# A change to a kernel

A Trainium2 kernel in raw Bass. Each change is traced through the code before it is run; then its result is given, and at the end why.

## The inputs

From the reference program:

~~~python
D_MODEL = 1024
BATCH = 1
SEQ = 512
DEPTH = 2
N_MIXERS = 2
D_FF = 4 * D_MODEL
RMS_EPS = 1e-6
NEG_INF = -1e30
GDN_HEADS = D_MODEL // 128
GDN_DK = 128
GDN_DV = 128
GDN_CONV = 5
GDN_CHUNK = 64
GDN_QKV = GDN_HEADS * (2 * GDN_DK + GDN_DV)
GDN_IN = GDN_QKV + GDN_HEADS * GDN_DV + 4 * GDN_HEADS
DSWA_CONFIGS = ((128, 1), (512, 4), (2048, 16))
DSWA_HEADS_PER_GROUP = 6
DSWA_HEAD_DIM = 64
DSWA_HEADS = len(DSWA_CONFIGS) * DSWA_HEADS_PER_GROUP
DSWA_WIDTH = DSWA_HEADS * DSWA_HEAD_DIM
REL_BUCKETS = 32
REL_MAX_DIST = 1024
N_LAYERS_A = (DEPTH + 1) // 2
N_LAYERS_B = DEPTH // 2
CTX_LEN = 256
GRID_W = 64
N_EVEN = (DEPTH + 1) // 2
N_ODD = DEPTH // 2
EPS = 1e-6
D_FOURIER = D_MODEL // 2
N_FOURIER_GROUPS = 4
FOURIER_GROUP_DIM = D_FOURIER // N_FOURIER_GROUPS
D_HYENA = D_MODEL // 2
HYENA_EMB_DIM = 33
HYENA_BANDS = (HYENA_EMB_DIM - 1) // 2
HYENA_FILTER_WIDTH = 64
HYENA_TARGET = 1e-2
HYENA_FAST_DECAY_PCT = 0.3
HYENA_SLOW_DECAY_PCT = 1.5
MLA_HEADS = 16
def setup_inputs(seed=0):
    out = dict(first_inputs(seed))
    for name, value in second_inputs(seed + 1).items():
        if name != "x":
            out[name + "_2"] = value
    return out
def setup_inputs(seed=0):
    import zlib
    import numpy as np
    out = dict(_drawn_inputs(seed))
    spreads = {}
    factors = {'norm_mix': 2.884,
     'norm_final': 2.813,
     'rel_bias': 7.22,
     'gdn_norm_w': 4.082,
     'ctx_2': 14.773,
     'norm1_2': 8.0,
     'norm2_2': 55.784,
     'b_mod_2': 3.84,
     'ffn_conv_b_2': 200.0,
     'hy_conv_b_2': 30.902,
     'hy_filt_b1_2': 8.0,
     'hy_filt_b2_2': 6.175,
     'hy_filt_b3_2': 5.754,
     'hy_freq_2': 8.0,
     'mla_q_a_norm_2': 200.0,
     'mla_kv_a_norm_2': 200.0,
     'mla_q_norm_2': 200.0,
     'mla_k_norm_2': 200.0,
     'norm_mlp': 5.451}
    for name, (base, spread) in spreads.items():
        noise = np.random.default_rng([zlib.crc32(name.encode()), seed]).standard_normal(out[name].shape)
        drawn = base * np.exp(spread * noise) if base else spread * noise
        out[name] = __import__('jax').numpy.asarray(drawn.astype(out[name].dtype))
    for name, factor in factors.items():
        out[name] = (out[name] * factor).astype(out[name].dtype)
    return out
~~~

## The kernel

This version passes the check below. Parts that the changes do not touch are left out, as marked.

~~~python
# ... lines 1 to 5 stand in the diff
F32 = mybir.dt.float32
F32R = mybir.dt.float32r
ALU = mybir.AluOpType
ACT = mybir.ActivationFunctionType
AX = mybir.AxisListType.X
P = 128
T = 512
TC = 256
# ... lines 14 to 22 left out
SMALL, LEVELS = 32, 5
# ... lines 24 to 30 left out
FDT = FD // P
HEADS, NOPE, ROPE, VD = 16, 64, 32, 64
QK = NOPE + ROPE
QR, KR = 256, 128
# ... lines 35 to 63 left out
class Gemm:
    def __init__(self, ap, by, kt, width=P, nt=KD, whole=None):
# ... lines 66 to 73 left out
        self.c0 = self.s0 = 0
        self.tiles = self.count
# ... lines 76 to 82 stand in the diff
        c = s = 0
        for g in gemms:
# ... lines 85 to 87 left out
        for g, after in zip(gemms, gemms[1:]):
# ... lines 89 to 93 left out
        self.block, self.next_sem = None, self.STAGE_SEMS
# ... lines 95 to 97 left out
        self.ps = [ctx.enter_context(nc.psum_tensor(f"bank{i}", [P, 512], F32)) for i in range(8)]
# ... lines 99 to 106 left out
    def stage(self, name, *signals, joined=False):
        nc = self.nc
        sems = [self.open_sems.enter_context(nc.semaphore(f"{name}_{s}", num=self.next_sem + k))
                for k, s in enumerate(signals)]
        self.next_sem += len(sems)
        if self.block is None:
            self.block = self.open_block.enter_context(nc.Block(name))
        yield (self.block, *sems)
        if not joined:
            self.open_block.close()
            self.block = None
            nc.all_engine_barrier(sems_to_clear=range(self.STAGE_SEMS, max(self.STAGE_SEMS + 1, self.next_sem)))
            self.open_sems.close()
            self.next_sem = self.STAGE_SEMS
# ... lines 121 to 152 left out
    def raw_chunk(self, eng, g, at, turn, per_turn=RING):
# ... lines 154 to 214 left out
    def parts(self, pe, g, n, at, k=None):
        pe.wait_ge(self.low_ready, n + (g.s0 + 1))
        return self.halves_of(g, at, k)
    def halves_of(self, g, at, k=None):
        return [t[:, (g.s0 + at) % SPLIT, 0:g.floats].rearrange("p (k m) -> p k m", k=k or g.kt) for t in (self.high, self.low)]
    def plain_chunk(self, pe, g, at, turn, per_turn=RING):
# ... lines 221 to 318 left out
class Norm:
# ... lines 320 to 322 left out
    behind = None
    def __init__(self, core, streams, squares=None):
        self.core, self.streams, self.to = core, streams, squares
    def signals(self, sems):
        self.squared, self.added, self.summed, self.rooted, self.scaled, self.rounded, self.parts_ready, self.order = sems
# ... lines 328 to 340 left out
    def take_root(self, act, s, n):
        act.wait_ge(self.summed, s + 1)
        act.activation(self.core.rstd[:, s, 0:n], self.core.ps[6 + s][:, 0:n], ACT.Sqrt, scale=1.0 / D,
                       bias=self.core.eps[:, 0:1]).then_inc(self.rooted, 1)
# ... lines 345 to 348 left out
    def roots(self, act):
# ... lines 350 to 373 left out
    def sums(self, dve, order):
        HALF = self.HALF
        for s, (x, out, n, gain, shift, parts) in enumerate(self.streams):
            sq = self.square_of(out)
# ... lines 378 to 380 left out
    def scale(self, dve, order):
        core, done = self.core, 0
# ... lines 383 to 385 left out
        before = None
# ... lines 387 to 398 left out
class LateNorm(Norm):
    late = True
    arrived = None
    behind = None
    def __init__(self, core, streams, shifts=()):
        self.core, self.streams, self.shifts = core, streams, shifts
        self.single = int(len(streams) == 1)
    def shift_parts(self, s):
        x, sq, n, gain, parts = self.streams[-1]
# ... lines 408 to 411 left out
        for s, (x, sq, n, gain, parts) in enumerate(self.streams):
# ... lines 413 to 424 left out
        for x, sq, n, gain, parts in self.streams:
# ... lines 426 to 429 left out
        for s, (x, sq, n, gain, parts) in enumerate(self.streams):
            self.take_root(act, s, n)
    def tensor(self, pe):
        for s, (x, sq, n, gain, parts) in enumerate(self.streams):
# ... lines 434 to 437 left out
        for s, (x, sq, n, gain, parts) in enumerate(self.streams):
# ... lines 439 to 449 left out
        for s, (x, sq, n, gain, parts) in enumerate(self.streams):
            dve.wait_ge(self.squared, s + 1)
            self.add_squares(order, dve, sq)
        for s, (x, sq, n, gain, parts) in enumerate(self.streams):
# ... lines 454 to 463 left out
    def normed(self, dve):
        x, sq, n, gain, parts = self.streams[0]
# ... lines 466 to 473 left out
    def __init__(self, core, name, g, streams, ctx, begun=0, spare=None, both=None):
        self.core, self.g, self.streams = core, g, streams
# ... lines 476 to 486 left out
        for (src, x, tokens, gate), lo in zip(self.streams, self.starts):
# ... lines 488 to 494 left out
        core, g = self.core, self.g
# ... lines 496 to 515 left out
        core, g, NT, KC = self.core, self.g, self.nt, self.kc
# ... lines 517 to 558 left out
        for (src, x, tokens, gate), lo in zip(self.streams, self.starts):
# ... lines 560 to 566 left out
        core, g, NT = self.core, self.g, self.nt
# ... lines 568 to 585 left out
def residual_gemm_stage(core, name, g, streams, joined=False):
# ... lines 587 to 608 left out
def mlp_stage(core, name, up, down, gain, behind, among=None, joined=False):
    LAST = 2
    with ExitStack() as ctx:
        both = [core.sb(f"{name}_down_{part}", [P, 2, down.kc, T], ctx, F32R) for part in ("high", "low")]
# ... lines 613 to 616 left out
        norm.behind = behind
# ... lines 618 to 690 left out
        self.core, self.wab, self.tri, self.eye, self.gates, self.conv, self.pick, self.gain = core, wab, tri, eye, gates, conv, pick, gain
        NC = self.NC
        self.ab = core.sb("ab", [P, NCH, 2 * NC], ctx)
        self.u, self.neg, self.e, self.w1, self.ln, self.last = [core.sb("gates_" + n, [P, NCH, 2 * NC], ctx)
                                                                 for n in ("u", "abs", "exp", "one_plus", "ln", "last")]
# ... lines 696 to 700 left out
        at = NCH * 2 * NC
# ... lines 702 to 767 left out
        ab, u, neg, e, w1, ln, last = self.ab, self.u, self.neg, self.e, self.w1, self.ln, self.last
# ... lines 769 to 966 left out
        self.core, self.g, self.silu, self.columns = core, g, silu, columns
# ... lines 968 to 1028 left out
    at = lambda c: slice(c * CH, (c + 1) * CH)
# ... lines 1030 to 1046 left out
        R, vn, vs, S = sb("R", [P, T]), sb("v_new", [P, T]), sb("v_rest", [P, T]), sb("S", [P, G4, DK])
        out = sb("o", [P, 2, T])
        o_sums_of, o_inv = sb("o_square_sums", [P, 2, NCH]), sb("o_inverse", [P, 2, NCH])
        ps = core.ps
# ... lines 1051 to 1630 left out
                def gate(p):
                    for hh in range(2):
                        dve.wait_ge(o_turned, 2 * p + hh + 1)
                        dve.scalar_tensor_tensor(out=gate_z[:, 2 * p + hh, :], in0=ps[hh][:, :], scalar=gain, in1=gate_z[:, 2 * p + hh, :],
                                                 op0=ALU.mult, op1=ALU.mult).then_inc(h_ready, 1)
# ... lines 1636 to 1699 left out
        self.core, self.bias0, self.bias12 = core, bias0, bias12
# ... lines 1701 to 1707 left out
        self.loaded, self.spread, self.masked, self.stored, self.laid = sems
# ... lines 1709 to 1792 left out
        ps = core.ps
# ... lines 1794 to 1990 left out
        self.scale = core.sb(f"mod{layer}_gain", [P, 2, 2, KD])
# ... lines 1992 to 1995 left out
    def gate(self, half, s):
        return self.raw[:, s, (half * 3 + 2) * KD:(half * 3 + 3) * KD]
# ... lines 1998 to 2011 left out
BOTH = T + TC
BLOCKS = BOTH // P
# ... lines 2014 to 2033 left out
        self.core, self.a, self.sn, self.w4 = core, a, sn, w4
# ... lines 2035 to 2040 left out
        self.loaded, self.sums, self.reduced, self.sines, self.order = sems
# ... lines 2042 to 2059 left out
        bias, freq = self.core.params("filt", layer, 1)[0:rows], self.core.params("filt", 3, 1)[0:rows]
# ... lines 2061 to 2117 left out
        ps = core.ps
# ... lines 2119 to 2254 left out
    bias = core.params("hy_cb")
# ... lines 2256 to 2308 left out
    bias = core.params("hy_bias")
# ... lines 2310 to 2320 left out
        ps = core.ps
# ... lines 2322 to 2495 left out
def ffn_stage(core, layer, up, down, mod, with_ctx, behind, joined=False):
# ... lines 2497 to 2501 left out
    bias = core.params("ffn_cb", layer * FDT, FDT)
# ... lines 2503 to 2505 left out
    with ExitStack() as ctx:
# ... lines 2507 to 2511 left out
        norm.behind = behind
# ... lines 2513 to 2518 left out
        with core.stage(f"ffn{layer}", "gate_drained", "value_drained", "convolved", "silued", "hidden_ready", "dve_order", "loop_order",
# ... lines 2520 to 2558 left out
            def _(dve):
# ... lines 2560 to 2565 left out
                def pair(m, o, j):
# ... lines 2567 to 2581 left out
                    gate = [acc[:, j % 2, col0[s]:col0[s] + tokens[s]] for s in streams]
# ... lines 2583 to 2609 left out
        self.core, self.g, self.pairs, self.wide = core, g, pairs, wide
# ... lines 2611 to 2620 left out
        ps = core.ps
        last = 6 + (self.FIRST - 1) % 2
# ... lines 2623 to 2702 left out
        last = self.multiply(pe, self.a(j), self.S3, False)
# ... lines 2704 to 2796 left out
def ffn_seven_stage(core, up, down, mod, pick, behind):
# ... lines 2798 to 2804 left out
    bias = core.params("ffn_cb", FDT, FDT)
    gain, move = mod.gain(1, 0), mod.shift(1, 0)
    banks = [core.ps[0:RING], core.ps[RING:RING + 2]]
    with ExitStack() as ctx:
# ... lines 2809 to 2811 left out
        norm.behind = behind
# ... lines 2813 to 2830 left out
        with core.stage("ffn1", *names, *SevenProducts.SIGNALS, *Norm.SIGNALS, *RowsGemm.SIGNALS) as (block, *sems):
# ... lines 2832 to 2911 left out
            def _(act):
# ... lines 2913 to 2930 left out
                def gate(j):
                    act.wait_ge(conv_sums, j + 1)
                    act.activation(GATE[:, :], GATE[:, :], ACT.Silu).then_inc(gated, 1)
# ... lines 2934 to 3118 left out
class HeadConstants:
    WIDTHS = dict(sum_nope=2 * 32, sum_rope=32, spread_nope=2 * P, spread_rope=P, repeat=P, repeat_swapped=P)
    COLS = sum(WIDTHS.values())
    @classmethod
# ... lines 3123 to 3128 stand in the diff
        sb = lambda name, shape: core.sb("mla_" + name, shape, ctx)
        rope = sb("rope", [P, 2, T])
# ... lines 3131 to 3133 left out
        kv_high, qa_high = core.sb("kv_latent_high", [P, BOTH], ctx, F32R), core.sb("q_latent_high", [P, 2, T], ctx, F32R)
        qa, ckv = kn[:, 5:7, 0:T], kn[:, 7, :]
        sq_pe, sq_q = inv_k[0:ROPE, :], sb("query_squares", [P, 6, T])
        by_token, std, spare = sb("token_std", [P, 2 * BLOCKS]), kr[:, 0:2, :], sq_q[:, :, :].rearrange("p a t -> p (a t)")
        sq, weighed = spare[:, 0:3 * BOTH].rearrange("p (k t) -> p k t", k=3), spare[:, 3 * BOTH:4 * BOTH]
        ps = core.ps
        def const(name, x=0, width=P):
            lo = HeadConstants.at(name) + x * width
            return consts[:, lo:lo + width]
# ... lines 3143 to 3146 left out
        rotary_key = at[0:ROPE, 3, :]
# ... lines 3148 to 3152 left out
        key_pieces = [("k", kind, s, lo, width) for kind in range(3) for lo, width in SPANS for s in range(QUADS)]
        query_pieces = [("q", kind, s, 0, T) for half in range(2) for kind in range(3) for s in (2 * half, 2 * half + 1)]
        BY_KIND, BY_HALF = len(key_pieces) // 3, len(query_pieces) // 2
        LAST_KEYS = len(key_pieces) - QUADS
# ... lines 3157 to 3169 stand in the diff
                else:
                    core.tile_sums(eng, g, 0)
            @block.sync
            def _(sp):
                for dst, src in ((rope, "rope"), (consts, "head_consts")):
                    sp.dma_start(whole(dst), a[src]).then_inc(loaded, 16)
# ... lines 3176 to 3193 stand in the diff
                        pe.wait_ge(values_kept, n - 3)
                    b, half = n // 2, n % 2
# ... lines 3196 to 3209 stand in the diff
                    for (lo, width), bank in zip(SPANS, (ps[p % 2], ps[2 + p % 2])):
                        last = core.product(pe, bank[:, 0:width], (wh[:, p, :], wl[:, p, :]),
                                            (kv_high[:, lo:lo + width], kv_low[:, lo:lo + width]), True, True)
                    last.then_inc(key_sums if p < 7 else core.chunk_done, 1)
                pe.wait_ge(key_rotated, 1)
                pe.wait_ge(key_squared, 8)
                for (lo, width), bank in zip(SPANS, KEY_SUMS):
                    for x in range(2):
                        for s in range(QUADS):
                            pe.matmul(strip(bank, s)[:, 0:width], const("sum_nope", x, 32), sq_k(2 * s + x, lo, width), start=x == 0, stop=False)
                    for s in range(QUADS):
                        last = pe.matmul(strip(bank, s)[:, 0:width], core.ones[0:ROPE, 0:32], sq_pe[:, lo:lo + width], start=False, stop=True)
                last.then_inc(key_normed, 1)
                def project(t):
                    wh, wl = core.parts(pe, g, 1 + t, 1 + t)
                    z = sum(sum(b) for b in BESIDE[:t])
# ... lines 3226 to 3232 stand in the diff
                            pe.wait_ge(q_rotated, t)
                        for kk in range(2):
                            last = core.product(pe, ps[x][:, :], (wh[:, kk * 4 + x, :], wl[:, kk * 4 + x, :]),
                                                (qa_high[:, kk, :], qa_low[:, kk, :]), kk == 0, kk == 1)
                        last.then_inc(q_sums if x < 3 else core.chunk_done, 1)
# ... lines 3238 to 3240 left out
                def sum_queries(half):
                    pe.wait_ge(q_squared, 2 * half + 2)
                    if half == 0:
                        pe.wait_ge(key_rooted, 1)
# ... lines 3245 to 3248 left out
                    last.then_inc(q_normed, 1)
                def spread_pieces(lo_z, hi_z):
                    for z in range(lo_z, hi_z):
                        who, kind, s, lo, width = PIECES[z]
                        if z == 0:
                            pe.wait_ge(key_inverted, 1)
                        if PIECES[z] == query_pieces[0]:
                            pe.wait_ge(q_inverted, 1)
                        if PIECES[z] == query_pieces[BY_HALF]:
                            pe.wait_ge(q_inverted, 2)
                        if z >= 3:
                            pe.wait_ge(scaled, z - 2)
                        pick = const("spread_nope", kind) if kind < 2 else const("spread_rope")
                        inv = inv_k if who == "k" else inv_q
                        pe.matmul(SPREAD[z % 3][:, 0:width], strip(pick, s), strip(inv, s)[:, lo:lo + width], start=True, stop=True) \
                          .then_inc(spread, 1)
# ... lines 3265 to 3269 left out
                sum_queries(1)
                spread_pieces(LAST_KEYS + BY_HALF, len(PIECES))
# ... lines 3272 to 3298 stand in the diff
                    else:
                        core.tile_sums(act, g_v, 0)
                    act.activation(v[:, n // 2, n % 2 * 512:(n % 2 + 1) * 512], ps[n % 4][:, :], ACT.Copy,
                                   scale=by_token[:, n // 2 * 2:n // 2 * 2 + 1]).then_inc(values_kept, 1)
                for p in range(8):
                    act.wait_ge(key_kept, p + 1)
                    for lo, width in SPANS:
                        last = act.activation(sq_k(p, lo, width), kn[:, p, lo:lo + width], ACT.Square)
                    last.then_inc(key_squared, 1)
                core.split_high(act, g, 2, 2, 0)
                act.wait_ge(key_normed, 1)
                for (lo, width), bank in zip(SPANS, KEY_SUMS):
                    last = act.activation(inv_k[:, lo:lo + width], bank[:, 0:width], ACT.Sqrt, scale=1.0 / QK, bias=core.eps[:, 0:1])
                last.then_inc(key_rooted, 1)
                for t in range(QUADS):
                    if t == 2:
                        act.wait_ge(q_normed, 1)
                    for x in range(3):
                        act.wait_ge(q_sums, 3 * t + x + 1)
                        square = act.activation(sq_q[:, t % 2 * 3 + x, :], ps[x][:, :], ACT.Square)
                        if x < 2:
                            act.activation(qn[:, 2 * t + x, :], ps[x][:, :], ACT.Copy).then_inc(q_copied, 1)
                        else:
                            square.then_inc(q_squared, 1)
# ... lines 3323 to 3326 left out
                    if t % 2:
                        rows = slice(64 * (t // 2), 64 * (t // 2) + 64)
                        act.wait_ge(q_normed, t // 2 + 1)
                        act.activation(inv_q[rows, :], QUERY_SUMS[rows, :], ACT.Sqrt, scale=1.0 / QK, bias=core.eps[rows, 0:1]).then_inc(q_rooted, 1)
            @block.vector
# ... lines 3332 to 3356 stand in the diff
                dve.tensor_tensor(key_rope[:, 0:T], key_rope[:, 0:T], partner[:, :], ALU.add).then_inc(key_rotated, 1)
# ... lines 3358 to 3364 stand in the diff
                dve.reciprocal(inv_k[:, :], inv_k[:, :]).then_inc(key_inverted, 1)
                dve.wait_ge(key_kept, 8)
                dve.wait_ge(key_rotated, 1)
                def rotate(t):
                    dve.wait_ge(q_squared, t + 1)
                    o.add(dve.scalar_tensor_tensor(out=qr[:, t, :], in0=ps[2][:, :], scalar=gain["q_r"], in1=cos, op0=ALU.mult, op1=ALU.mult))
                    core.tile_sums(dve, g, 1 + t)
                    dve.scalar_tensor_tensor(out=partner[:, :], in0=ps[3][:, :], scalar=gain["q_sw"], in1=sin, op0=ALU.mult, op1=ALU.mult) \
                       .then_inc(q_rotated, 1)
                    dve.wait_ge(q_rotated, t + 1)
                    o(dve.tensor_tensor(qr[:, t, :], qr[:, t, :], partner[:, :], ALU.add))
                def scale_pieces(lo_z, hi_z):
                    for z in range(lo_z, hi_z):
                        who, kind, s, lo, width = PIECES[z]
                        dve.wait_ge(spread, z + 1)
# ... lines 3380 to 3386 left out
                        ins.then_inc(scaled, 1)
                def invert_queries(half):
                    rows = slice(64 * half, 64 * half + 64)
                    dve.wait_ge(q_rooted, half + 1)
                    dve.reciprocal(inv_q[rows, :], inv_q[rows, :]).then_inc(q_inverted, 1)
# ... lines 3392 to 3397 left out
                scale_pieces(2 * BY_KIND, LAST_KEYS + BY_HALF)
                rotate(3)
# ... lines 3400 to 3406 stand in the diff
    HIGHS = 3
    TILES = HEADS // 2
    HALF = BLOCKS // 2
    RING_EXPS = 2 * BLOCKS
    flat = spare.rearrange("p a t -> p (a t)")
    IN_SPARE = flat.shape[1] // T
    with ExitStack() as ctx:
# ... lines 3414 to 3418 left out
        q_rounded, k_rounded = q_heads[0:QK + 1], k_heads[0:QK + 1]
        q_rest, k_rest = [core.sb("attend_rest_" + name, [QK, 2, n], ctx, F32R) for name, n in (("q", T), ("k", BOTH))]
        neg = sb("neg_max", [P, QB, QK + 1])
# ... lines 3422 to 3424 left out
        ps = core.ps
# ... lines 3426 to 3432 left out
        both = [t[:, 1:HIGHS, :].rearrange("p b t -> p (b t)")[:, 0:2 * T].rearrange("p (b k t) -> p b k t", b=2, k=1) for t in (k_heads, q_heads)]
        rows = RowsGemm(core, "mla_out", g_out, [(tiles_of(qn), core.x, T, gate)], ctx, begun=2, both=both)
        with core.stage("mla_attend", *names, *RowsGemm.SIGNALS, joined=True) as (block, staged0, staged1, prepared, rounded, q_rest_ready, k_rest_ready, score_sums, maxed, rows_turned, row_ready,
                                                  t_sums, exped, added, weighed, totalled, inverted, o_ready, dve_order, *sems):
# ... lines 3437 to 3442 left out
            @block.sync
            def _(sp):
# ... lines 3445 to 3450 stand in the diff
                    for dst, plain, turned in ((qs, qn, qr), (ks, kn, kr)):
                        sp.dma_start(dst[0:NOPE, s, :], plain[NOPE * two:NOPE * two + NOPE, n // 2, :]).then_inc(staged[s], 16)
                        sp.dma_start(dst[NOPE:QK, s, :], turned[ROPE * four:ROPE * four + ROPE, n // 4, :]).then_inc(staged[s], 16)
                core.stream_weights(sp, g_out.c0 + g_out.count)
            @block.gpsimd
            def _(pool):
                def rest(n):
                    pool.wait_ge(rounded, n + 1)
                    if n >= 2:
# ... lines 3460 to 3465 stand in the diff
                        rest(n + 1)
                    for x in range(1, BLOCKS):
# ... lines 3468 to 3472 left out
                        first = exps(n, 0) if x == 1 else total[:, n % 2, :]
                        pool.tensor_tensor(total[:, n % 2, :], first, exps(n, x), ALU.add).then_inc(added, 1)
# ... lines 3475 to 3481 stand in the diff
                        if n:
# ... lines 3483 to 3485 left out
                    for part, (lo, width) in enumerate(KEY_BANKS):
                        last = pe.matmul(ps[2 * (x % 2) + part][:, 0:width], q_rounded[0:QK, n % HIGHS, x * P:(x + 1) * P],
                                         k_rounded[0:QK, n % HIGHS, lo:lo + width], start=True, stop=True)
# ... lines 3489 to 3494 left out
                def exact(n, x):
# ... lines 3496 to 3501 left out
                    pe.matmul(bank, k_rest[:, r, at], q_rounded[0:QK, h, :], start=True, stop=False)
# ... lines 3503 to 3508 stand in the diff
                    if x == 0 and p:
# ... lines 3510 to 3513 left out
                    last.then_inc(weighed, 1)
# ... lines 3515 to 3536 left out
                def freed(pe, b):
# ... lines 3538 to 3540 left out
                    elif b < 6:
                        pe.wait_ge(exped, HEADS * BLOCKS)
# ... lines 3543 to 3546 left out
            def _(act):
# ... lines 3548 to 3553 left out
                def row(n):
                    act.wait_ge(rows_turned, n + 1)
                    act.activation(q_rounded[ROW:ROW + 1, n % HIGHS, :], ps[0][ROW:ROW + 1, :], ACT.Copy).then_inc(row_ready, 1)
                def exponential(n, x):
                    act.wait_ge(t_sums, n * BLOCKS + x + 1)
                    if n >= 2:
# ... lines 3560 to 3572 stand in the diff
                            round_head(n + 1, k_rounded, ks).then_inc(rounded, 1)
                        if x == QB and n < HEADS:
                            row(n)
                        if n == HEADS and x == 1:
                            act.wait_ge(t_sums, (HEADS - 1) * BLOCKS)
                            rows.begin_high(act, o_ready)
                rows.scalar(act, lambda: act.wait_ge(o_ready, TILES))
# ... lines 3580 to 3587 stand in the diff
                    dve.reciprocal(inverse, SUMS[:, :]).then_inc(inverted, 1)
                    dve.wait_ge(inverted, p + 1)
                    dve.wait_ge(weighed, (p + 1) * BLOCKS)
                    dve.tensor_tensor(qn[:, p, :], WEIGHED[:, :], inverse, ALU.mult).then_inc(o_ready, 1)
                for n in range(HEADS):
# ... lines 3593 to 3648 left out
def gdn_constants():
# ... lines 3650 to 3654 left out
    joined = [(r // (2 << l) == c // (2 << l)) & (late(l) != (c // (1 << l) % 2 == 1)) for l in range(LEVELS)]
# ... lines 3656 to 3678 left out
def spread(table):
# ... lines 3680 to 3726 left out
def pick_constants():
    pick = np.zeros((P, 4, P), np.float32)
# ... lines 3729 to 3742 left out
def program(nc, a, out):
    with ExitStack() as ctx:
        gemm = {name: Gemm(a[name], *cut) for name, *cut in GEMMS}
        core = Core(nc, ctx, list(gemm.values()))
        x = core.x = core.sb("x", [P, KD, T])
        core.rstd = core.sb("rstd", [P, 2, T])
        core.ones, core.ident, core.eps = core.sb("ones", [P, P]), core.sb("ident", [P, P]), core.sb("eps", [P, 1])
        par = core.sb("params", [P, PARAM_COLS])
        core.params = lambda name, lo=0, n=None: par[:, PARAM_AT[name] + lo:PARAM_AT[name] + (PARAMS[name] if n is None else lo + n)]
        pick = core.sb("pick", [P, 4, P])
        mod_columns = core.sb("mod_columns", [P, 2 * 2 * 6 * KD])
        stored = ctx.enter_context(nc.semaphore("stored"))
        with ExitStack() as out_of_gdn:
# ... lines 3756 to 3775 left out
            behind = residual_gemm_stage(core, "gdn_out", gemm["gdn_out"], [(tiles_of(gate_z), x, T, None)], joined=True)
        behind = mlp_stage(core, "mlp0", gemm["mlp0_up"], gemm["mlp0_down"], core.params("mlp", 0, 8), behind, joined=True)
        with ExitStack() as win:
# ... lines 3779 to 3788 left out
            behind = residual_gemm_stage(core, "window_out", gemm["dswa_out"], [(tiles_of(qkv), x, T, None)], joined=True)
        xc = core.xc = core.sb("ctx", [P, KD, TC])
# ... lines 3791 to 3793 left out
        mod = [Modulation(core, layer) for layer in range(2)]
        modulation_stage(core, mod_columns, mod)
        with ExitStack() as mix:
# ... lines 3797 to 3812 left out
            behind = residual_gemm_stage(core, "mixer_out", gemm["fh_out"], [(tiles_of(core.h), x, T, mod[0].gate(0, 0)),
                                                                             (tiles_of(core.hc, 0, TC), xc, TC, mod[0].gate(0, 1))], joined=True)
        behind = ffn_stage(core, 0, gemm["ffn0_up"], gemm["ffn0_down"], mod[0], True, behind, joined=True)
        with ExitStack() as mla:
            at = core.sb("mla_latents", [P, 4, BOTH], mla)
            with ExitStack() as inner:
                parts = [core.halves("mla_in", T, inner), core.halves("mla_in_ctx", TC + 2, inner)]
                h, hc = core.sb("mla_h", [P, KD, T], inner), core.sb("mla_h_ctx", [P, KD, TC], inner)
                norm = LateNorm(core, [(x, h, T, mod[1].gain(0, 0), parts[0]), (xc, hc, TC, mod[1].gain(0, 1), parts[1])],
                                [mod[1].shift(0, s) for s in range(2)])
                norm.behind = behind
                mla_in_stage(core, gemm["mla_in"], norm, parts, at, core.sb("mla_shift", [P, gemm["mla_in"].tiles, 2], inner))
            qn, kn = core.sb("mla_q_plain", [P, HEADS // 2, T], mla), core.sb("mla_k_plain", [P, HEADS // 2, BOTH], mla)
            qr, kr = core.sb("mla_q_turned", [P, HEADS // 4, T], mla), core.sb("mla_k_turned", [P, HEADS // 4, BOTH], mla)
# ... lines 3827 to 3834 stand in the diff
            def _(sp):
                sp.dma_start(out, x[:, :, :]).then_inc(stored, 16)
                sp.wait_ge(stored, 16)
GEMMS = (("gdn_in", "tiles", KD), ("mod", "plain", 2), ("gdn_out", "rows", 1), ("mlp0_up", "tiles", KD), ("mlp0_down", "rows", 1),
         ("dswa_in", "tiles", KD), ("dswa_out", "rows", 1), ("mlp1_up", "tiles", KD), ("mlp1_down", "rows", 1),
         ("fh_in", "tiles", KD), ("fh_out", "rows", 2, P, KD // 2), ("ffn0_up", "tiles", KD),
         ("ffn0_down", "rows", 2, P, KD // 2), ("mla_in", "tiles", KD), ("mla_v", "plain", KD),
         ("mla_qk", "tiles", KD), ("mla_out", "rows", 1), ("ffn1_up", "tiles", KD, P, KD, 2 * SevenProducts.FIRST), ("ffn1_down", "rows", 1))
def arrays_of(a):
# ... lines 3844 to 3850 left out
    return dict(
# ... lines 3852 to 3860 left out
        mod=np.concatenate([lay_chunks(a["w_mod_2"][layer], 2, 4 * P) for layer in range(2)]),
# ... lines 3862 to 3867 left out
        mla_v=np.ascontiguousarray(ukv.reshape(KR, HEADS, NOPE + VD)[:, :, NOPE:]).reshape(1, P, HEADS * VD),
        mla_out=lay_rows_chunks(a["mla_w_o_2"][0]),
# ... lines 3870 to 3880 left out
~~~

## The check

Each version is built for the chip and then run in the instruction-level simulator with its race detector on. The run must end, and the outputs must be finite and agree with the reference within bounds. A version can fail by a data race, a semaphore race, a deadlock, NaN or inf, wrong values, a read of memory that it has not written, or a refusal by the build. The simulator fills memory that was never written with NaN and refuses most reads of bytes that still belong to an earlier tile. The race detector takes semaphore waits and drains, with what follows from them, as order. Queue order serves between TensorE's matmuls and transposes, except in the row-tile case below; on another engine it does not order a compute instruction's write after an earlier compute instruction's read, whatever the distance. It also counts as data races, when nothing orders them, two engines on one PSUM bank and 32-partition quadrant, reads included; two matmuls from different row tiles of one tiling mode into one bank and quadrant; and two Pool instructions in which different Q7 cores both read or both write the same 16 partitions, the cores being counted from each operand's start partition. A wait on an engine's compute instruction covers its earlier compute instructions. Most reads of SBUF or PSUM bytes last written under another tensor's name are refused, padding included.

## Change 1, to the kernel above

~~~diff
--- before.py
+++ after.py
@@ -1,5 +1,6 @@
 from contextlib import ExitStack, contextmanager
 import math
+from typing import NamedTuple
 import numpy as np
 import concourse.bass as bass
 from concourse import mybir
@@ -76,7 +77,7 @@
         self.per = RING
         self.next, self.ahead = None, 0
 class Core:
-    STAGE_SEMS = 170
+    STAGE_SEMS = 166
     def __init__(self, nc, ctx, gemms):
         self.nc, self.ctx = nc, ctx
         self.gemms = gemms
@@ -3123,6 +3124,11 @@
     def at(cls, name):
         names = list(cls.WIDTHS)
         return sum(cls.WIDTHS[n] for n in names[:names.index(name)])
+class HeadsReady(NamedTuple):
+    scaled: object
+    first_half: int
+    all_heads: int
+    q_normed: object
 def mla_heads_stage(core, a, g_v, g, at, qa_low, kv_low, v, qn, qr, kn, kr):
     QUADS = HEADS // 4
     with ExitStack() as ctx:
@@ -3157,13 +3163,18 @@
         PIECES = key_pieces[:LAST_KEYS] + query_pieces[:BY_HALF] + key_pieces[LAST_KEYS:] + query_pieces[BY_HALF:]
         BESIDE = ((), (2, 2, 2, 2), (0, 2, 3, 3), (2, 3, 3, 2))
         assert sum(sum(b) for b in BESIDE) == LAST_KEYS + BY_HALF
-        names = ("kv_squared", "q_latent_squared", "kv_weighed", "token_sums", "kv_sums", "q_latent_sums", "token_rooted", "kv_rooted",
-                 "q_latent_rooted", "token_inverted", "kv_ready", "kv_rounded", "kv_rest", "qa_ready", "qa_rounded", "qa_rest", "value_sums", "values_kept", "latent_order", "loaded", "key_turned", "key_rotated", "key_sums", "key_squared", "key_kept", "key_normed", "key_rooted", "key_inverted",
-                 "q_sums", "q_copied", "q_squared", "q_rotated", "q_normed", "q_rooted", "q_inverted", "spread", "scaled", "dve_order")
-        with core.stage("mla_heads", *names) as (block, kv_squared, q_latent_squared, kv_weighed, token_sums, kv_sums, q_latent_sums, token_rooted, kv_rooted,
-                                                 q_latent_rooted, token_inverted, kv_ready, kv_rounded, kv_rest, qa_ready, qa_rounded, qa_rest, value_sums, values_kept, latent_order, loaded, key_turned, key_rotated, key_sums, key_squared, key_kept, key_normed, key_rooted,
-                                              key_inverted, q_sums, q_copied, q_squared, q_rotated, q_normed, q_rooted, q_inverted, spread,
-                                              scaled, dve_order):
+        KV_SQUARED, Q_LATENT_SQUARED, TOKEN_ROOTED, KV_ROOTED, Q_LATENT_ROOTED = range(1, 6)
+        KV_WEIGHED, TOKEN_INVERTED, KV_READY, KV_ROUNDED, QA_READY, QA_ROUNDED = range(1, 7)
+        TOKEN_SUMS, KV_SUMS, Q_LATENT_SUMS, KEY_TURNED = range(1, 5)
+        KV_REST, QA_REST = range(1, 3)
+        names = ("roots", "latents", "latent_sums", "latent_rests", "value_sums", "values_kept", "latent_order", "loaded",
+                 "key_rotated", "key_sums", "key_squared", "key_kept", "key_normed", "key_rooted", "key_inverted", "q_sums",
+                 "q_copied", "q_squared", "q_rotated", "q_normed", "q_rooted", "q_inverted", "spread", "scaled",
+                 "dve_order")
+        with core.stage("mla_heads", *names, joined=True) as (block, roots, latents, latent_sums, latent_rests, value_sums, values_kept, latent_order, loaded,
+                                                              key_rotated, key_sums, key_squared, key_kept, key_normed, key_rooted, key_inverted, q_sums,
+                                                              q_copied, q_squared, q_rotated, q_normed, q_rooted, q_inverted, spread, scaled,
+                                                              dve_order):
             def wait_key(eng, p):
                 if p < 7:
                     eng.wait_ge(key_sums, p + 1)
@@ -3176,18 +3187,18 @@
                 core.stream_weights(sp, g.c0 + g.count)
             @block.tensor
             def _(pe):
-                pe.wait_ge(kv_squared, 1)
+                pe.wait_ge(roots, KV_SQUARED)
                 for b in range(BLOCKS):
                     last = pe.matmul(ps[7][:, 2 * b:2 * b + 2], sq[:, 2, b * P:(b + 1) * P], core.ones[:, 0:2], start=True, stop=True)
-                last.then_inc(token_sums, 1)
+                last.then_inc(latent_sums, 1)
                 for (lo, width), bank in zip(SPANS, (ps[4], ps[5])):
                     last = pe.matmul(bank[:, 0:width], core.ones[:, :], sq[:, 2, lo:lo + width], start=True, stop=True)
-                last.then_inc(kv_sums, 1)
-                pe.wait_ge(q_latent_squared, 1)
+                last.then_inc(latent_sums, 1)
+                pe.wait_ge(roots, Q_LATENT_SQUARED)
                 for k in range(2):
                     last = pe.matmul(ps[6][:, :], core.ones[:, :], sq[:, k, 0:T], start=k == 0, stop=k == 1)
-                last.then_inc(q_latent_sums, 1)
-                pe.wait_ge(kv_weighed, 1)
+                last.then_inc(latent_sums, 1)
+                pe.wait_ge(latents, KV_WEIGHED)
                 w = core.raw_chunk(pe, g_v, 0, 0)
                 for n in range(2 * BLOCKS):
                     if n >= 4:
@@ -3196,14 +3207,14 @@
                     last = pe.matmul(ps[n % 4][:, :], weighed[:, b * P:(b + 1) * P], w[:, half * 512:(half + 1) * 512], start=True, stop=True)
                     last.then_inc(value_sums if n < 2 * BLOCKS - 1 else core.chunk_done, 1)
                 pe.wait_ge(loaded, 32)
-                pe.wait_ge(kv_rooted, 1)
-                pe.wait_ge(q_latent_rooted, 1)
+                pe.wait_ge(roots, KV_ROOTED)
+                pe.wait_ge(roots, Q_LATENT_ROOTED)
                 pe.matmul(ps[4][:, :], const("repeat")[0:ROPE], rotary_key[:, 0:T], start=True, stop=True)
                 pe.matmul(ps[5][:, 0:TC], const("repeat")[0:ROPE], rotary_key[:, T:BOTH], start=True, stop=True)
-                pe.matmul(ps[6][:, :], const("repeat_swapped")[0:ROPE], rotary_key[:, 0:T], start=True, stop=True).then_inc(key_turned, 1)
+                pe.matmul(ps[6][:, :], const("repeat_swapped")[0:ROPE], rotary_key[:, 0:T], start=True, stop=True).then_inc(latent_sums, 1)
                 wh, wl = core.parts(pe, g, 0, 0)
                 pe.wait_ge(values_kept, 2 * BLOCKS)
-                pe.wait_ge(kv_rest, 1)
+                pe.wait_ge(latent_rests, KV_REST)
                 for p in range(8):
                     if p >= 2:
                         pe.wait_ge(key_kept, p - 1)
@@ -3226,7 +3237,7 @@
                     for x in range(4):
                         if t == 0 and x == 0:
                             pe.wait_ge(key_kept, 8)
-                            pe.wait_ge(qa_rest, 1)
+                            pe.wait_ge(latent_rests, QA_REST)
                         elif t and x < 2:
                             pe.wait_ge(q_copied, 2 * (t - 1) + x + 1)
                         elif t and x == 2:
@@ -3272,27 +3283,27 @@
             @block.gpsimd
             def _(pool):
                 core.split_low(pool, g, 0, SPLIT)
-                pool.wait_ge(kv_rounded, 1)
-                pool.tensor_tensor(kv_low[:, :], ckv[:, :], kv_high[:, :], ALU.subtract).then_inc(kv_rest, 1)
-                pool.wait_ge(qa_rounded, 1)
-                pool.tensor_tensor(qa_low[:, :, :], qa[:, :, :], qa_high[:, :, :], ALU.subtract).then_inc(qa_rest, 1)
+                pool.wait_ge(latents, KV_ROUNDED)
+                pool.tensor_tensor(kv_low[:, :], ckv[:, :], kv_high[:, :], ALU.subtract).then_inc(latent_rests, 1)
+                pool.wait_ge(latents, QA_ROUNDED)
+                pool.tensor_tensor(qa_low[:, :, :], qa[:, :, :], qa_high[:, :, :], ALU.subtract).then_inc(latent_rests, 1)
                 core.split_low(pool, g, SPLIT)
             @block.scalar
             def _(act):
-                act.activation(sq[:, 2, :], at[:, 2, :], ACT.Square).then_inc(kv_squared, 1)
-                act.activation(sq[:, 0:2, 0:T], at[:, 0:2, 0:T], ACT.Square).then_inc(q_latent_squared, 1)
+                act.activation(sq[:, 2, :], at[:, 2, :], ACT.Square).then_inc(roots, 1)
+                act.activation(sq[:, 0:2, 0:T], at[:, 0:2, 0:T], ACT.Square).then_inc(roots, 1)
                 act.activation(sq_pe[:, :], rotary_key, ACT.Square)
-                act.wait_ge(token_sums, 1)
-                act.activation(by_token[:, :], ps[7][:, 0:2 * BLOCKS], ACT.Sqrt, scale=1.0 / KR, bias=core.eps[:, 0:1]).then_inc(token_rooted, 1)
+                act.wait_ge(latent_sums, TOKEN_SUMS)
+                act.activation(by_token[:, :], ps[7][:, 0:2 * BLOCKS], ACT.Sqrt, scale=1.0 / KR, bias=core.eps[:, 0:1]).then_inc(roots, 1)
                 core.split_high(act, g, 0, 0, 0)
-                act.wait_ge(kv_sums, 1)
+                act.wait_ge(latent_sums, KV_SUMS)
                 for (lo, width), bank in zip(SPANS, (ps[4], ps[5])):
                     last = act.activation(std[:, 1, lo:lo + width], bank[:, 0:width], ACT.Sqrt, scale=1.0 / KR, bias=core.eps[:, 0:1])
-                last.then_inc(kv_rooted, 1)
+                last.then_inc(roots, 1)
                 core.split_high(act, g, 1, 1, 0)
-                act.wait_ge(q_latent_sums, 1)
-                act.activation(std[:, 0, 0:T], ps[6][:, :], ACT.Sqrt, scale=1.0 / QR, bias=core.eps[:, 0:1]).then_inc(q_latent_rooted, 1)
-                act.wait_ge(token_inverted, 1)
+                act.wait_ge(latent_sums, Q_LATENT_SUMS)
+                act.activation(std[:, 0, 0:T], ps[6][:, :], ACT.Sqrt, scale=1.0 / QR, bias=core.eps[:, 0:1]).then_inc(roots, 1)
+                act.wait_ge(latents, TOKEN_INVERTED)
                 for n in range(2 * BLOCKS):
                     if n < 2 * BLOCKS - 1:
                         act.wait_ge(value_sums, n + 1)
@@ -3332,25 +3343,25 @@
             def _(dve):
                 o = Order(dve, dve_order)
                 latent = Order(dve, latent_order)
-                dve.tensor_scalar(weighed[:, :], at[:, 2, :], core.params("kv_a"), None, ALU.mult).then_inc(kv_weighed, 1)
-                dve.wait_ge(token_rooted, 1)
-                dve.reciprocal(by_token[:, :], by_token[:, :]).then_inc(token_inverted, 1)
-                dve.wait_ge(kv_rooted, 1)
+                dve.tensor_scalar(weighed[:, :], at[:, 2, :], core.params("kv_a"), None, ALU.mult).then_inc(latents, 1)
+                dve.wait_ge(roots, TOKEN_ROOTED)
+                dve.reciprocal(by_token[:, :], by_token[:, :]).then_inc(latents, 1)
+                dve.wait_ge(roots, KV_ROOTED)
                 latent(dve.reciprocal(std[:, 1, :], std[:, 1, :]))
-                dve.wait_ge(kv_weighed, 1)
-                dve.tensor_tensor(ckv[:, :], weighed[:, :], std[:, 1, :], ALU.mult).then_inc(kv_ready, 1)
-                dve.wait_ge(kv_ready, 1)
-                dve.tensor_copy(kv_high[:, :], ckv[:, :]).then_inc(kv_rounded, 1)
-                dve.wait_ge(q_latent_rooted, 1)
+                dve.wait_ge(latents, KV_WEIGHED)
+                dve.tensor_tensor(ckv[:, :], weighed[:, :], std[:, 1, :], ALU.mult).then_inc(latents, 1)
+                dve.wait_ge(latents, KV_READY)
+                dve.tensor_copy(kv_high[:, :], ckv[:, :]).then_inc(latents, 1)
+                dve.wait_ge(roots, Q_LATENT_ROOTED)
                 latent(dve.reciprocal(std[:, 0, 0:T], std[:, 0, 0:T]))
                 for k in range(2):
                     last = dve.scalar_tensor_tensor(out=qa[:, k, :], in0=at[:, k, 0:T], scalar=core.params("q_a", k, 1), in1=std[:, 0, 0:T],
                                                     op0=ALU.mult, op1=ALU.mult)
-                last.then_inc(qa_ready, 1)
-                dve.wait_ge(qa_ready, 1)
-                dve.tensor_copy(qa_high[:, :, :], qa[:, :, :]).then_inc(qa_rounded, 1)
+                last.then_inc(latents, 1)
+                dve.wait_ge(latents, QA_READY)
+                dve.tensor_copy(qa_high[:, :, :], qa[:, :, :]).then_inc(latents, 1)
                 dve.wait_ge(loaded, 32)
-                dve.wait_ge(key_turned, 1)
+                dve.wait_ge(latent_sums, KEY_TURNED)
                 o.add(dve.scalar_tensor_tensor(out=key_rope[:, 0:T], in0=ps[4][:, :], scalar=gain["k_r"], in1=cos, op0=ALU.mult, op1=ALU.mult))
                 o.add(dve.tensor_scalar(key_rope[:, T:BOTH], ps[5][:, 0:TC], gain["k_r"], None, ALU.mult))
                 o(dve.scalar_tensor_tensor(out=partner[:, :], in0=ps[6][:, :], scalar=gain["k_sw"], in1=sin, op0=ALU.mult, op1=ALU.mult))
@@ -3358,7 +3369,7 @@
                 for p in range(8):
                     wait_key(dve, p)
                     if p == 5:
-                        dve.wait_ge(qa_rest, 1)
+                        dve.wait_ge(latent_rests, QA_REST)
                     dve.tensor_copy(kn[:, p, T:BOTH], ps[2 + p % 2][:, 0:TC])
                     dve.tensor_copy(kn[:, p, 0:T], ps[p % 2][:, :]).then_inc(key_kept, 1)
                 dve.wait_ge(key_rooted, 1)
@@ -3400,7 +3411,8 @@
                 scale_pieces(LAST_KEYS + BY_HALF, LAST_KEYS + BY_HALF + QUADS)
                 invert_queries(1)
                 scale_pieces(LAST_KEYS + BY_HALF + QUADS, len(PIECES))
-def mla_attend_stage(core, qn, qr, kn, kr, v, spare, spare_q, spare_sums, g_out, gate):
+    return HeadsReady(scaled, LAST_KEYS + BY_HALF + QUADS, len(PIECES), q_normed)
+def mla_attend_stage(core, heads, qn, qr, kn, kr, v, spare, spare_q, spare_sums, g_out, gate):
     QB = T // P
     ROW = QK
     SLOTS = 2
@@ -3445,6 +3457,10 @@
                 core.stream_weights(sp, core.sent - RING)
                 for n in range(HEADS):
                     s, two, four = n % SLOTS, n % 2, n % 4
+                    if n == 0:
+                        sp.wait_ge(heads.scaled, heads.first_half)
+                    if n == HEADS // 2:
+                        sp.wait_ge(heads.scaled, heads.all_heads)
                     if n >= SLOTS:
                         sp.wait_ge(q_rest_ready, n - SLOTS + 1)
                         sp.wait_ge(k_rest_ready, n - SLOTS + 1)
@@ -3460,6 +3476,9 @@
                         pool.wait_ge(t_sums, (n - 1) * BLOCKS)
                     pool.tensor_tensor(k_rest[:, n % 2, :], ks[:, n % SLOTS, :], k_rounded[0:QK, n % HIGHS, :], ALU.subtract) \
                         .then_inc(k_rest_ready, 1)
+                pool.wait_ge(heads.q_normed, 2)
+                pool.memset(neg[:, :, :], 0.0)
+                pool.memset(k_rounded[ROW:ROW + 1, :, :].bitcast(F32), 1.0).then_inc(prepared, 1)
                 rest(0)
                 for n in range(HEADS):
                     if n + 1 < HEADS:
@@ -3475,7 +3494,6 @@
                 core.split_low(pool, g_out)
             @block.tensor
             def _(pe):
-                pe.wait_ge(prepared, 1)
                 def scores(n, x):
                     if x == 0:
                         pe.wait_ge(rounded, n + 1)
@@ -3503,6 +3521,8 @@
                     pe.matmul(bank, k_rounded[0:QK, h, at], q_rest[:, r, :], start=False, stop=False)
                     if x == 0:
                         pe.wait_ge(row_ready, n + 1)
+                    if n == 0 and x == 0:
+                        pe.wait_ge(prepared, 1)
                     pe.matmul(bank, k_rounded[:, h, at], q_rounded[:, h, :], start=False, stop=True).then_inc(t_sums, 1)
                 def weigh(p, x):
                     pe.wait_ge(exped, (2 * p + 1) * BLOCKS + x + 1)
@@ -3560,13 +3580,14 @@
                         act.wait_ge(weighed, (n - 2) // 2 * BLOCKS + x + 1)
                         act.wait_ge(added, (n - 2) * (BLOCKS - 1) + max(1, x))
                     act.activation(exps(n, x), ps[4 + x % 2][:, :], ACT.Exp, scale=QK ** -0.5).then_inc(exped, 1)
-                act.wait_ge(prepared, 1)
                 round_head(0, q_rounded, qs)
                 round_head(0, k_rounded, ks).then_inc(rounded, 1)
                 for n in range(HEADS + 1):
                     for x in range(BLOCKS):
                         if n >= 1:
                             exponential(n - 1, x)
+                        if n == 0 and x == 1:
+                            act.wait_ge(heads.scaled, heads.all_heads)
                         if x == 1 and n + 1 < HEADS:
                             round_head(n + 1, q_rounded, qs)
                         if x == 3 and n + 1 < HEADS:
@@ -3580,8 +3601,6 @@
             @block.vector
             def _(dve):
                 o = Order(dve, dve_order)
-                dve.memset(k_rounded[ROW:ROW + 1, :, :].bitcast(F32), 1.0)
-                dve.memset(neg[:, :, :], 0.0).then_inc(prepared, 1)
                 dve.wait_ge(prepared, 1)
                 def divide(p):
                     dve.wait_ge(totalled, p + 1)
@@ -3827,8 +3846,8 @@
             v = core.sb("mla_v", [P, BLOCKS, HEADS * VD], mla)
             with ExitStack() as inner:
                 qa_low, kv_low = core.sb("q_latent_low", [P, 2, T], inner, F32R), core.sb("kv_latent_low", [P, BOTH], inner, F32R)
-                mla_heads_stage(core, a, gemm["mla_v"], gemm["mla_qk"], at, qa_low, kv_low, v, qn, qr, kn, kr)
-            behind = mla_attend_stage(core, qn, qr, kn, kr, v, at[:, :, :], xc[:, :, :], pick[:, :, :], gemm["mla_out"], mod[1].gate(0, 0))
+                heads = mla_heads_stage(core, a, gemm["mla_v"], gemm["mla_qk"], at, qa_low, kv_low, v, qn, qr, kn, kr)
+            behind = mla_attend_stage(core, heads, qn, qr, kn, kr, v, at[:, :, :], xc[:, :, :], pick[:, :, :], gemm["mla_out"], mod[1].gate(0, 0))
         ffn_seven_stage(core, gemm["ffn1_up"], gemm["ffn1_down"], mod[1], pick, behind)
         with core.stage("store") as (block,):
             @block.sync
~~~

### Trace

1. Hunks in order.
- `NamedTuple` import and `HeadsReady`: carry `scaled`, two counts and `q_normed`.
- `STAGE_SEMS` 170 to 166: first stage semaphore number.
- `mla_heads` names: sixteen semaphores merge into `roots`, `latents`, `latent_sums`, `latent_rests`; `joined=True` drops the barrier and the clear.
- Tensor, Pool, ScalarE and VectorE hunks: waits renamed to counts; banks `ps[4..7]`.
- Return value: `first_half = LAST_KEYS + BY_HALF + QUADS`, `all_heads = len(PIECES)`.
- Attend SP: waits on `scaled` at n = 0 and n = 8.
- Attend Pool: waits `q_normed >= 2`, then the memsets of `neg` and of row 96 of `k_rounded`, with `prepared`.
- Attend TensorE: the `prepared` wait moves into `exact(0, 0)`.
- Attend ScalarE: `prepared` wait removed; `scaled >= all_heads` added at n = 0, x = 1.
- Attend VectorE: memsets removed. The call site passes `heads`.

2. Semaphore numbers. The heads stage has 25 names, numbers 166 to 190. Attend adds 18 names plus `RowsGemm.SIGNALS`, and stays joined into `ffn1`, whose name lists are left out. The chip has 256 semaphores. The total, and whether 166 to 169 were free, cannot be formed from the printed lines.

3. Merged counters: can two different increments meet one wait?
- `roots`: ScalarE only. Order: kv square 1, q square 2, `by_token` root 3, kv root 4, q root 5. This matches `range(1, 6)`.
- `latents`: VectorE only. `weighed` 1, reciprocal 2, `ckv` 3, `kv_high` 4, `qa` 5, `qa_high` 6. This matches.
- `latent_sums`: TensorE only. Token 1, kv 2, q latent 3, `repeat_swapped` 4. The Trainium skill, "PSUM — Partial Sum Buffer", states that matmuls complete in program order.
- `latent_rests`: Pool only; `kv_low` 1, `qa_low` 2, each behind its own `latents` wait.
Every counter has a single incrementing engine, and the check lets a wait on an engine's compute instruction cover that engine's earlier compute instructions. No ambiguous wait appears.

4. Cycle among the merged waits? TensorE waits `roots >= 5` after the value matmuls. ScalarE reaches count 5 needing only `latent_sums >= 3`, which is issued earlier. The waited events are the same as before, so the merge adds no cycle.

5. Piece counts. With two `SPANS` and QUADS = 4, `key_pieces` has 24 and `query_pieces` 12; LAST_KEYS = 20, BY_HALF = 6. The `BESIDE` sum is 8 + 8 + 10 = 26, which agrees. PIECES 0–19 are keys, 20–25 queries of quads 0 and 1, 26–29 the last keys (kind 2, second span, all quads), 30–35 queries of quads 2 and 3. So `first_half` = 30, `all_heads` = 36.

6. Attend DMA reads. Head n reads `qn`/`kn` tile n // 2 and `qr`/`kr` tile n // 4. Heads 0–7 need tiles 0–3 and quads 0–1: the key pieces of those quads and queries 20–25, which `scaled >= 30` covers. Heads 8–15 need 30–35, covered by `scaled >= 36` at n = 8. `rotate(3)` writes `qr[:, 3]`, which only heads 12–15 read. Reads are closed.

7. Attend DMA writes into `qs`, `ks`. Their definition (lines 3414–3418) is left out. If they are new tensors, they may take bytes freed by the heads `ctx` or by `qa_low`/`kv_low`; if they are views of `spare_q` (`xc`), the heads stage does not touch them in the printed lines. At `scaled >= 30` VectorE has passed `rotate(3)`, which waited `q_squared >= 4`, `tile_sums(g, 4)` and `q_rotated >= 4`. So `qa_high`, `qa_low`, `kv_*`, `partner` and `rope` are finished. Still live: `inv_q`, `inv_k`-free `consts`, `sq_q` slots read by `sum_queries(1)`. Piece 26 onward is issued after `sum_queries(1)` on TensorE, so `scaled >= 30` covers `sq_q` too. Only `consts` and `inv_q` stay live until piece 35. An overlap with them depends on unseen addresses.

8. Pool memsets. Both operands are SBUF, legal for Pool; row 96 starts a quadrant. `pool.wait_ge(heads.q_normed, 2)` follows `sum_queries(1)`, hence all projections and all `sq_q` reads. Not covered, among others: VectorE's `rotate(3)`, which reads `cos`, `sin`, `partner`; the ScalarE root into `inv_q[64:128]`; spreads 26–35 reading `consts`, `inv_k`, `inv_q`. Do `neg` or `k_heads` reuse those bytes? `k_heads` is `[.., 3, 768]` fp32, 9216 bytes a partition. If it is the first new tensor and the allocator reuses freed space, it could lie on `qa_low`/`kv_low` (4096 + 3072 bytes) and then on `rope`. The allocation lines and the allocator rule are left out, so this remains possible but not shown.

9. The two memsets against each other. `neg` spans partitions 0–127, so core 6 writes partitions 96–111 of `neg`; the second operand starts at partition 96 and is counted as core 0. No semaphore lies between the two. The check counts "two Pool instructions in which different Q7 cores both read or both write the same 16 partitions" as a data race, with cores counted from each operand's start partition. First instruction: start 0, partitions 96–111 written by core 6. Second: start 96, partition 96 written by core 0. Both write the group 96–111 through different cores. The Trainium skill, "GPSIMD Engine Reference", states that consecutive Pool instructions are no barrier between cores: a core starts the next instruction while others still write. `pool.memset(neg...)` carries no increment and no wait or drain follows it. The rule speaks of partitions, not bytes, so the separate tensors do not clearly exempt the pair. This is a race on every schedule, provided `sb("neg_max", [P, ...])` has P = 128 partitions, which it does.

10. Neighbours. Before: the heads Pool instructions all start at partition 0. After: `rest(0)` writes `k_rest[0:96]` and reads `k_rounded[0:96]` from partition 0, so group 96–111 is untouched; its wait `rounded >= 1` does not order it, but no clash arises there. The later `total` adds follow `exped`, which follows `prepared` through `exact(0, 0)`.

11. Removed `prepared` waits. ScalarE's `round_head(0)` writes rows below 96 if it matches `q_rounded[0:QK]`; its body is left out. Row 96 of `k_rounded` is read only in the last matmul of `exact`, behind the moved wait. VectorE keeps its wait before touching `neg`. `scores(0, x)` writes `ps[0..3]` after `rounded`, which follows `scaled >= 30`, so projections are drained; whether `SPREAD` or `QUERY_SUMS` share those banks is left out. `exps` in `at` are written after `scaled >= 36`.

12. Weighing. The semaphore merge and the piece counts close. The semaphore range and the byte reuse rest on unseen lines. The unordered Pool pair of step 9 stands on printed lines and matches the check's Q7 rule, and the byte reuse of steps 7, 8 and 11 would also show as a data race. The forecast is a data race at the two Pool memsets.

Verdict before the run: it fails with a data race (chance of passing: 30 in 100).

### Result

The version failed with a data race.

~~~text
RaceCondition: Serialization hazard (Pool instruction with Q7 core 6 writing SBUF partitions 96-111 then Pool instruction with Q7 core 0 writing SBUF partitions 96-111): the earlier instruction is Pool instruction #383 and engine Pool is only synchronized with Pool instructions through #381 when the current instruction issues; two Q7 cores both reading, or both writing, the same 16 SBUF partitions at the same time can corrupt data and hang the Pool engine (seen on trn2 hardware). Make the Pool engine wait for the earlier instruction's completion before it issues the current one.
Earlier instruction:
I-16009 :  PL Memset wait:S[mla_heads_q_normed]>=2 out=[dt.float32@attend_neg_max_set:[[388, 128], [1, 388]]] mode=Const constant=0 
Current instruction:
I-16010 :  PL Memset out=[dt.float32@attend_rounded_k_set+221184:[[2304, 1], [1, 2304]]] mode=Const constant=1065353216  update:S[mla_attend_prepared]++1
~~~

## Trying a fix

Step 9 found it: the `neg` memset is #383, I-16009, core 6, and row 96 of `k_rounded` is I-16010, core 0; Pool is synchronized only through #381. The first memset needs its own increment and a Pool wait; the moved readiness count then becomes two.

~~~diff
--- before.py
+++ after.py
@@ -3478,5 +3478,6 @@
                         .then_inc(k_rest_ready, 1)
                 pool.wait_ge(heads.q_normed, 2)
-                pool.memset(neg[:, :, :], 0.0)
+                pool.memset(neg[:, :, :], 0.0).then_inc(prepared, 1)
+                pool.wait_ge(prepared, 1)
                 pool.memset(k_rounded[ROW:ROW + 1, :, :].bitcast(F32), 1.0).then_inc(prepared, 1)
                 rest(0)
@@ -3523,5 +3524,5 @@
                         pe.wait_ge(row_ready, n + 1)
                     if n == 0 and x == 0:
-                        pe.wait_ge(prepared, 1)
+                        pe.wait_ge(prepared, 2)
                     pe.matmul(bank, k_rounded[:, h, at], q_rounded[:, h, :], start=False, stop=True).then_inc(t_sums, 1)
                 def weigh(p, x):
@@ -3602,5 +3603,5 @@
             def _(dve):
                 o = Order(dve, dve_order)
-                dve.wait_ge(prepared, 1)
+                dve.wait_ge(prepared, 2)
                 def divide(p):
                     dve.wait_ge(totalled, p + 1)
~~~

Pool issues the second memset only after the first completes, so cores 6 and 0 no longer overlap. TensorE and VectorE wait for both increments, and Pool's added wait is for nothing but its own memset, so no cycle appears. `rest(0)` stays below partition 96. What weighs against a pass is byte reuse under `k_rounded` or the staged heads, hidden until now and dependent on left-out allocations. Chance of passing: 74 in 100.

The patched version passed the check.

The run confirms that a completion wait between the two memsets closes the race, and that no second fault shows in the simulator; the patched version was not run on a chip. The patch cures the fault and keeps the whole change. It gives up the overlap of the two memsets. VectorE's wait for 2 keeps the failing version's order, both memsets first; whether `neg` alone would do there rests on left-out lines.

## Why change 1 failed

The deciding rule comes from the check and the message: two Q7 cores must not write one group of 16 partitions unordered, whichever tensors they write, and the cores are counted from each operand's start partition. In the original kernel both memsets ran on VectorE, outside that rule.

The message says that such a pair can corrupt data and hang the Pool engine, as seen on trn2 hardware.

The trace in hindsight. Step 9 decided it. Step 1 is false in "sixteen semaphores merge": with `key_turned` there are seventeen (5 + 6 + 4 + 2), which is why 38 names become 25. Step 2 gives the chip 256 semaphores; that is the number of one NeuronCore. Step 4's "needing only `latent_sums >= 3`" passes over the `split_high` calls on ScalarE's way, whose waits are left out. Step 7 is false in "Only `consts` and `inv_q` stay live until piece 35": `qn` and `qr`, which attend's DMAs read, are among other tensors still in use; of the freed ones, the claim rested on left-out lines. Steps 2, 7, 8 and 11 rested on left-out name lists, allocations and banks. Step 10's "all start at partition 0" passes over the heads stage's `split_low` calls, whose body is left out. The patched version keeps the same semaphore numbers, `scaled` waits and `q_normed` wait, so those doubts close for the simulator: the range builds and no reuse race is reported. The doubt whether separate tensors exempt the pair is settled: they do not.

To carry over. For two Pool compute instructions, neighbours or not, compare the start partitions of their operands: if different Q7 cores, counted from those starts, both write, or both read, the same 16-partition group, look for a completion wait or a drain between them. After adding an increment to a shared semaphore, recount every wait on it.
